# A change to a kernel

A Trainium2 kernel in Tile. Each change is traced through the code before it is run; then its result is given, and at the end why.

## The inputs

From the reference program:

~~~python
D_MODEL = 1024
BATCH = 1
SEQ = 2048
DEPTH = 2
GRID_W = 64
CTX_LEN = 256
EPS = 1e-6
N_DIR = 2
CONV_K = 3
SSD_HEADS = 6
SSD_HEAD_DIM = 64
SSD_GROUPS = 2
SSD_HPG = SSD_HEADS // SSD_GROUPS
SSD_STATE = 64
SSD_CHUNK = 128
SSD_WIDTH = SSD_HEADS * SSD_HEAD_DIM
GDN_HEADS = 4
GDN_HEAD_DIM = 64
GDN_CHUNK = 64
GDN_WIDTH = GDN_HEADS * GDN_HEAD_DIM
ATTN_Q_HEADS = 6
ATTN_KV_HEADS = 2
ATTN_GROUP = ATTN_Q_HEADS // ATTN_KV_HEADS
ATTN_HEAD_DIM = 64
ATTN_WIDTH = ATTN_Q_HEADS * ATTN_HEAD_DIM
ATTN_KV_WIDTH = ATTN_KV_HEADS * ATTN_HEAD_DIM
ATTN_BLOCK = 128
ROPE_THETA = 10000.0
D_MIX = SSD_WIDTH + GDN_WIDTH + ATTN_WIDTH
CONV_SPLITS = (SSD_WIDTH, SSD_GROUPS * SSD_STATE, SSD_GROUPS * SSD_STATE, GDN_WIDTH, GDN_WIDTH, GDN_WIDTH)
CONV_DIM = sum(CONV_SPLITS)
PROJ_SPLITS = (CONV_DIM, SSD_WIDTH, N_DIR * SSD_HEADS, GDN_WIDTH, N_DIR * GDN_HEADS, N_DIR * GDN_HEADS,
               ATTN_WIDTH, ATTN_KV_WIDTH, ATTN_KV_WIDTH, ATTN_WIDTH)
def setup_inputs(seed: int = 0) -> dict:
    key = jax.random.key(seed)
    ks = jax.random.split(key, 24)
    f32 = jnp.float32
    def nrm(k, shape, s):
        return jax.random.normal(k, shape, f32) * s
    def dt_bias_init(k, shape):
        dt = jnp.exp(jax.random.uniform(k, shape, f32, math.log(1e-3), math.log(1e-1)))
        return dt + jnp.log(-jnp.expm1(-dt))
    return {
        'x': nrm(ks[0], (BATCH, SEQ, D_MODEL), 1.0),
        'c': nrm(ks[1], (BATCH, D_MODEL), 1.0),
        'ctx': nrm(ks[2], (BATCH, CTX_LEN, D_MODEL), 1.0),
        'c_ctx': nrm(ks[3], (D_MODEL,), 1.0),
        'norm_w': 1.0 + nrm(ks[4], (DEPTH, D_MODEL), 0.02),
        'w_mod': nrm(ks[5], (DEPTH, D_MODEL, 3 * D_MODEL), D_MODEL ** -0.5),
        'b_mod': nrm(ks[6], (DEPTH, 3 * D_MODEL), 0.01),
        'w_in': nrm(ks[7], (DEPTH, D_MODEL, PROJ_DIM), D_MODEL ** -0.5),
        'conv_w': nrm(ks[8], (DEPTH, CONV_K, CONV_DIM), CONV_K ** -0.5),
        'conv_b': nrm(ks[9], (DEPTH, CONV_DIM), 0.01),
        'ssd_A_log': jnp.log(jax.random.uniform(ks[10], (DEPTH, N_DIR, SSD_HEADS), f32, 1.0, 16.0)),
        'ssd_dt_bias': dt_bias_init(ks[11], (DEPTH, N_DIR, SSD_HEADS)),
        'ssd_D': 1.0 + nrm(ks[12], (DEPTH, SSD_HEADS), 0.1),
        'ssd_norm_w': 1.0 + nrm(ks[13], (DEPTH, SSD_WIDTH), 0.02),
        'gdn_A_log': jnp.log(jax.random.uniform(ks[14], (DEPTH, N_DIR, GDN_HEADS), f32, 1.0, 16.0)),
        'gdn_dt_bias': dt_bias_init(ks[15], (DEPTH, N_DIR, GDN_HEADS)),
        'gdn_norm_w': 1.0 + nrm(ks[16], (DEPTH, GDN_HEAD_DIM), 0.02),
        'q_norm_w': 1.0 + nrm(ks[17], (DEPTH, ATTN_HEAD_DIM), 0.02),
        'k_norm_w': 1.0 + nrm(ks[18], (DEPTH, ATTN_HEAD_DIM), 0.02),
        'w_out': nrm(ks[19], (DEPTH, D_MIX, D_MODEL), D_MIX ** -0.5),
    }
def setup_inputs(seed=0):
    import zlib
    import numpy as np
    out = dict(_drawn_inputs(seed))
    spreads = {}
    factors = {'ctx': 3.143,
     'norm_w': 3.513,
     'b_mod': 3.564,
     'conv_b': 8.0,
     'ssd_D': 22.448,
     'ssd_norm_w': 14.906,
     'gdn_norm_w': 8.0,
     'q_norm_w': 8.0,
     'k_norm_w': 8.0}
    for name, (base, spread) in spreads.items():
        noise = np.random.default_rng([zlib.crc32(name.encode()), seed]).standard_normal(out[name].shape)
        drawn = base * np.exp(spread * noise) if base else spread * noise
        out[name] = jnp.asarray(drawn.astype(out[name].dtype))
    for name, factor in factors.items():
        out[name] = (out[name] * factor).astype(out[name].dtype)
    return out
~~~

## The kernel

This version passes the check below. Parts that the changes do not touch are left out, as marked.

~~~python
from contextlib import ExitStack
import numpy as np
import concourse.bass as bass
import concourse.tile as tile
from concourse import mybir
from concourse._compat import with_exitstack
F32 = mybir.dt.float32
F32R = mybir.dt.float32r
AF = mybir.ActivationFunctionType
ALU = mybir.AluOpType
AX = mybir.AxisListType
PSUM = bass.MemoryType.PSUM
DRAM = bass.MemoryType.DRAM
P = 128
D = 1024
KD = D // P
LC, LX = 256, 2048
NTOK = LC + LX
NT = NTOK // P
TC = LC // P
DEPTH = 2
EPS = 1e-6
# ... lines 23 to 30 left out
GT = 768
def rev(t):
    return TC - 1 - t if t < TC else NT + TC - 1 - t
def _consts():
    k = np.arange(P)
    kk, ii = k[:, None], k[None, :]
    same = (kk // 64) == (ii // 64)
    loc = np.arange(64)[None, :]
    kl = kk % 64
    parts = dict(
        ident=np.eye(P),
        suf=kk > ii, sub=kk < ii, lef=kk <= ii, geb=kk >= ii,
        guf=(kk > ii) & same, gub=(kk < ii) & same, glef=(kk <= ii) & same, ggeb=(kk >= ii) & same,
        cle=kl <= loc, cge=kl >= loc, clt=kl < loc, cgt=kl > loc,
        ones=np.ones((P, P)),
        par=(kk // 64) == np.arange(2)[None, :],
        two=(kk % 2) == np.arange(2)[None, :],
# ... lines 48 to 54 left out
    return off, np.concatenate(arrs, axis=1)
# ... lines 56 to 68 left out
def hybrid_kernel(ctx, tc, x, c, ctx_in, c_ctx, norm_w, w_mod, b_mod, w_in, conv_w, conv_b, ssd_A_log,
# ... lines 70 to 73 left out
    lay = ctx.enter_context(tc.tile_pool(reuse_waits="tile", name="lay", bufs=2))
    dram = ctx.enter_context(tc.tile_pool(name="dram", bufs=1, space=DRAM))
# ... lines 76 to 79 left out
    def cc(n):
        o, w = C_OFF[n]
        return cst[:, o:o + w]
    ident = cc("ident")
# ... lines 84 to 87 left out
    def rsqrt(out_ap, in_ap, n):
        nc.gpsimd.tensor_tensor(out=out_ap, in0=in_ap, in1=mhalf[:, :n], op=ALU.pow)
    sch = const.tile([P, KD, 4], F32R, name="sch")
    with tc.tile_pool(reuse_waits="tile", name="ini", bufs=1) as ini:
# ... lines 92 to 100 left out
    zn_d = dram.tile([NT, P, 640], F32, name="zn_d")
    zt_d = dram.tile([384, NTOK], F32, name="zt_d")
    qt_d = dram.tile([P, HQ, NTOK], F32, name="qt_d")
    pre_d = dram.tile([NT, P, 4, 4, 64], F32, name="pre_d")
# ... lines 105 to 110 left out
    o_d = dram.tile([NT, P, 256], F32, name="o_d")
# ... lines 112 to 114 left out
    mx_d = dram.tile([D, NTOK], F32, name="mx_d")
# ... lines 116 to 126 left out
    def layer_tiles():
        lv = lay.tile([P, 80], F32, name="lv")
# ... lines 129 to 132 left out
    def layer_vectors(l, L, ps=None):
        lv = L[0]
        with ExitStack() as vx:
# ... lines 136 to 147 left out
            pt = ps("ptv")
# ... lines 149 to 152 left out
    def layer_rows(l, L):
        lv, mod, rowv, qkw = L
# ... lines 155 to 161 left out
    def modulation(l, L, ps=None, parts=(0, 1), hook=None, wmp=None):
        lv, mod, rowv, qkw = L
# ... lines 164 to 166 left out
        with ExitStack() as vx:
# ... lines 168 to 172 left out
            for nb in (0, 2, 1, 3, 4, 5):
# ... lines 174 to 196 left out
                if nb < 4:
                    pt = ps("pmt")[:, 0:8]
                    for j in range(4):
                        nc.tensor.matmul(pt[:, 2 * j:2 * j + 2], mr[:, j * P:(j + 1) * P], two, start=True, stop=True)
                    mt = mod[nb % 2][:, 4 * (nb // 2):4 * (nb // 2) + 4, :]
# ... lines 202 to 206 left out
                else:
                    pt = ps("pmt")[0:2, :]
# ... lines 209 to 214 left out
    for l in range(DEPTH):
        last = l == DEPTH - 1
        if l == 0:
            L = layer_tiles()
            def first():
# ... lines 220 to 224 left out
        lv, mod, rowv, qkw = L
# ... lines 226 to 231 left out
        with ExitStack() as ax:
            xp = ax.enter_context(tc.tile_pool(reuse_waits="tile", name="xp", bufs=2))
            npool = ax.enter_context(tc.tile_pool(reuse_waits="tile", name="np", bufs=2))
# ... lines 235 to 237 left out
            cp = ax.enter_context(tc.tile_pool(reuse_waits="tile", name="cp", bufs=2))
            ptr = ax.enter_context(tc.tile_pool(reuse_waits="tile", name="ptr", bufs=3, space=PSUM))
# ... lines 240 to 248 left out
            def qk_tile(t, ps, h0, nh):
                W = nh * 64
                sq = npool.tile([P, 5, 64], F32, name="qsq", tag="qsq", bufs=1)
                nc.scalar.activation(out=sq[:, :nh, :].rearrange("p h d -> p (h d)"), in_=ps[:, :W], func=AF.Square)
                ss = npool.tile([P, 2, 5], F32, name="qss")
# ... lines 254 to 287 left out
                for a, b in ((0, 3), (3, 5)):
                    pt = ptr.tile([P, 4, P], F32R, name="ptq", tag="pt")
# ... lines 290 to 301 left out
            def prep(t0, tb):
                j = 1 if t0 + tb < TC else 0
                xs = []
                for u in range(2):
                    t = t0 + tb + u
                    xt = xp.tile([P, D], F32, name="xt", bufs=2)
                    nc.sync.dma_start(xt, src_tile(l, t))
                    sq = xp.tile([P, D], F32, name="sq", bufs=1)
                    ss = xp.tile([P, 2], F32, name="ss", bufs=4)
# ... lines 311 to 317 left out
                for k2 in range(KD // 2):
                    pt = ptr.tile([P, 2, 256], F32, name="pt")
# ... lines 320 to 346 left out
            for g, (t0, ntl) in enumerate(GRP):
                for bi, (kind, c0, w, arg) in enumerate(blocks):
# ... lines 349 to 394 left out
                    else:
                        for m in range(w // P):
                            ch = c0 // P + m
# ... lines 398 to 430 left out
                            if kind == "t":
                                nc.gpsimd.tensor_copy(halo[:, ch, :], raw[:, 768:770])
                                n0 = GT if g < 2 else GT + 1
# ... lines 434 to 448 left out
                                else:
                                    b0 = t0 * P - 1
                                    nc.sync.dma_start(cv_d[r0, b0:b0 + n0], th[:, :n0])
        with ExitStack() as bx:
# ... lines 453 to 459 left out
            def banks(nx, n):
                psx.close()
                psg[:] = [nx and psx.enter_context(tc.tile_pool(reuse_waits="tile", name="ps_x", bufs=nx, space=PSUM)),
                          psx.enter_context(tc.tile_pool(reuse_waits="tile", name="ps_g", bufs=n, space=PSUM)), 0]
            def slot(name):
                return psg[1].tile([P, 512], F32, name=name, tag="g")
# ... lines 466 to 499 left out
            def unit_main(h, q0, qn, k0t, k1t, st, sp=()):
# ... lines 501 to 503 left out
                pend = []
                def pv():
# ... lines 506 to 511 left out
                for kt in range(k0t, k1t):
                    ks = slice(kt * P, (kt + 1) * P)
                    pt = aslot("pst")
# ... lines 515 to 568 left out
            def attention():
# ... lines 570 to 572 left out
                mb = [unit_max(*un, st) for un, st in zip(big, sb)]
# ... lines 574 to 619 left out
            gp = gpx.enter_context(tc.tile_pool(reuse_waits="tile", name="gp", bufs=1))
            gqx = ExitStack()
            gq = gqx.enter_context(tc.tile_pool(reuse_waits="tile", name="gq", bufs=1))
            ot0 = TC if last else 0
# ... lines 624 to 631 left out
            kdc = gp.tile([P, NT, 2, 4], F32, name="kdc")
            dsc = gp.tile([P, NT, 2, 4], F32, name="dsc")
            def gating():
                with tc.tile_pool(reuse_waits="tile", name="gw", bufs=1) as gw:
                    xg = gw.tile([P, NT, 20], F32, name="xg")
                    nc.vector.tensor_tensor(out=xg, in0=gates[:, :, 0:20], in1=rowv[:, None, 0:20].to_broadcast([P, NT, 20]), op=ALU.add)
                    e = gw.tile([P, NT, 20], F32, name="e")
                    nc.scalar.activation(out=e, in_=xg, func=AF.Abs)
                    nc.scalar.activation(out=e, in_=e, func=AF.Exp, scale=-1.0)
                    u = gw.tile([P, NT, 20], F32, name="u")
                    nc.vector.tensor_scalar(out=u, in0=e, scalar1=2.0, scalar2=None, op0=ALU.add)
# ... lines 643 to 646 left out
                    w = gw.tile([P, NT * 20], F32, name="w")
                    nc.vector.tensor_tensor(out=w, in0=uf, in1=uf, op=ALU.mult)
                    p_ = gw.tile([P, NT * 20], F32, name="p_")
                    nc.vector.tensor_scalar(out=p_, in0=w, scalar1=1.0 / 17.0, scalar2=None, op0=ALU.mult)
                    for q in (15, 13, 11, 9, 7, 5, 3):
                        nc.vector.scalar_tensor_tensor(out=p_, in0=p_, scalar=1.0 / q, in1=w, op0=ALU.add, op1=ALU.mult)
                    nc.vector.scalar_tensor_tensor(out=p_, in0=p_, scalar=1.0, in1=uf, op0=ALU.add, op1=ALU.mult)
                    nc.vector.tensor_scalar(out=xf, in0=xf, scalar1=0.0, scalar2=None, op0=ALU.max)
                    nc.vector.scalar_tensor_tensor(out=sp.rearrange("p a b -> p (a b)"), in0=p_, scalar=2.0, in1=xf,
                                                   op0=ALU.mult, op1=ALU.add)
                    na = gw.tile([P, 20], F32, name="na")
                    nc.scalar.activation(out=na, in_=rowv[:, 20:40], func=AF.Exp)
                    nc.vector.tensor_scalar(out=na, in0=na, scalar1=-1.0, scalar2=None, op0=ALU.mult)
                    nc.vector.tensor_tensor(out=al, in0=sp, in1=na[:, None, :].to_broadcast([P, NT, 20]), op=ALU.mult)
                    nc.scalar.copy(out=alh, in_=al)
                    nc.vector.tensor_tensor(out=all_, in0=al, in1=alh.bitcast(F32), op=ALU.subtract)
                    nc.scalar.activation(out=be, in_=gates[:, :, 20:28], func=AF.Tanh, scale=0.5)
                    nc.vector.tensor_scalar(out=be, in0=be, scalar1=0.5, scalar2=0.5, op0=ALU.mult, op1=ALU.add)
                    def sums(mask, o, n):
                        pa = slot("pa")
                        nc.tensor.matmul(pa[:, 0:NT * n], mask, al[:, :, o:o + n], start=True, stop=True)
                        return pa[:, 0:NT * n].rearrange("p (t h) -> p t h", h=n)
                    eg = gw.tile([P, NT, 8], F32, name="eg")
                    for d, (m, m2) in enumerate((("glef", "guf"), ("ggeb", "gub"))):
                        ds_ = slice(4 * d, 4 * d + 4)
# ... lines 672 to 678 stand in the diff
                            if dst is eg_d:
                                nc.vector.tensor_copy(bi_.rearrange("p (h t) -> p h t", h=4), src[:, :, 4 * d:4 * d + 4].rearrange("p t h -> p h t"))
                            else:
                                nc.vector.tensor_copy(bi_.rearrange("p (t h) -> p t h", h=4), src[:, :, 4 * d:4 * d + 4])
                            pb = slot("pb")
                            nc.tensor.transpose(pb[0:72, 0:P], bi_, ident)
                            bt = gw.tile([72, P], F32, name="bt", bufs=2)
                            nc.vector.tensor_copy(bt, pb[0:72, 0:P])
                            if dst is eg_d:
                                nc.sync.dma_start(dst[d].rearrange("h t n -> (h t) n"), bt)
                            else:
                                for b in range(4):
                                    nc.sync.dma_start(dst[d, :, b % 2, b // 2], bt[:, 32 * b:32 * b + 32])
                    for ch in range(2):
# ... lines 693 to 699 stand in the diff
                        pv = sums(cc("ones"), o, 6)
                        for g in range(2):
                            hs = slice(g * 64, g * 64 + 64)
                            nc.scalar.activation(out=etg[hs, :, d, :], in_=pv[hs, :, 3 * g:3 * g + 3], func=AF.Exp)
                    nc.vector.tensor_tensor(out=dtd, in0=dtd, in1=sp[:, :, 0:12], op=ALU.mult)
            def ssd_states(S):
                with tc.tile_pool(reuse_waits="tile", name="sw1", bufs=2) as sw:
                    nc.gpsimd.memset(S[:, 0, :, :], 0.0)
                    for t in range(NT):
                        xb = sw.tile([P, 4, P], F32, name="xb")
                        nc.sync.dma_start(xb, cv_d[0:512, t * P:(t + 1) * P].rearrange("(m p) n -> p m n", p=P))
                        pt = slot("pt")
                        for m in range(4):
                            nc.tensor.transpose(pt[:, m * P:(m + 1) * P], xb[:, m, :], ident)
                        xn = sw.tile([P, 6, 64], F32, name="xn")
                        nc.scalar.copy(out=xn.rearrange("p h d -> p (h d)"), in_=pt[:, 0:384])
                        bn = sw.tile([P, P], F32, name="bn")
                        nc.vector.tensor_copy(bn, pt[:, 384:512])
                        if t >= ot0:
# ... lines 719 to 721 left out
                        nc.vector.tensor_tensor(out=xd[:, 1], in0=xn, in1=dtd[:, rev(t), 6:12, None].to_broadcast([P, 6, 64]), op=ALU.mult)
                        pst = slot("pst")
# ... lines 724 to 727 left out
                        if t < NT - 1:
                            nc.scalar.copy(out=S[:, t + 1, 0, :], in_=pst[:, 0:192])
                        if rev(t) < NT - 1:
                            nc.vector.tensor_copy(S[:, rev(t) + 1, 1, :], pst[:, 192:384])
                    for p in range(NT - 1):
                        tm = sw.tile([P, 6, 64], F32, name="tm", bufs=1)
                        nc.vector.tensor_tensor(out=tm, in0=S[:, p].rearrange("p a (h d) -> p (a h) d", d=64),
                                                in1=etg[:, p].rearrange("p a h -> p (a h)")[:, :, None].to_broadcast([P, 6, 64]), op=ALU.mult)
                        sv = S[:, p + 1].rearrange("p a n -> p (a n)")
                        nc.vector.tensor_tensor(out=sv, in0=sv, in1=tm.rearrange("p h d -> p (h d)"), op=ALU.add)
            def ssd_out(S):
                with tc.tile_pool(reuse_waits="tile", name="sw2", bufs=2) as sw:
                    def front(t):
                        tr = rev(t)
# ... lines 742 to 745 left out
                        zz = sw.tile([P, 384], F32, name="zz")
                        nc.sync.dma_start(zz, zn_d[t, :, 0:384])
                        m1 = sw.tile([P, 6, P], F32, name="m1")
                        nc.gpsimd.tensor_tensor(out=m1, in0=cc("geb")[:, None, :].to_broadcast([P, 6, P]),
# ... lines 750 to 758 left out
                        for g in range(2):
                            hs = slice(g * 64, g * 64 + 64)
# ... lines 761 to 787 left out
                    def middle(t, xn, zz, wq, yf, y2):
# ... lines 789 to 791 left out
                        nc.vector.tensor_tensor(out=yf, in0=py[:, 0:384], in1=yf, op=ALU.add)
                        nc.gpsimd.tensor_tensor(out=yf, in0=yf, in1=zz, op=ALU.mult)
                        sq = sw.tile([P, 2], F32, name="sq")
                        nc.scalar.activation(out=y2, in_=yf, func=AF.Square, accum_out=sq[:, 0:1])
                        nc.vector.tensor_scalar(out=sq[:, 0:1], in0=sq[:, 0:1], scalar1=1.0 / 384, scalar2=4 * EPS, op0=ALU.mult, op1=ALU.add)
                        rsqrt(sq[:, 1:2], sq[:, 0:1], 1)
                        nc.vector.tensor_scalar(out=yf, in0=yf, scalar1=sq[:, 1:2], scalar2=None, op0=ALU.mult)
                        return t, yf
                    def back(t, yf):
                        pt = slot("pt")
                        mt = sw.tile([P, 3, P], F32, name="mt", bufs=1)
                        for m in range(3):
                            nc.tensor.transpose(pt[:, m * P:(m + 1) * P], yf[:, m * P:(m + 1) * P], ident)
                        for m in range(3):
                            nc.scalar.activation(out=mt[:, m, :], in_=pt[:, m * P:(m + 1) * P], func=AF.Copy, scale=lv[:, 76 + m:77 + m])
                        nc.sync.dma_start(mx_d[0:384, t * P:(t + 1) * P].rearrange("(m p) n -> p m n", p=P), mt)
                    cur = front(ot0)
                    for t in range(ot0, NT):
                        mid = middle(*cur)
                        if t + 1 < NT:
                            cur = front(t + 1)
# ... lines 813 to 815 left out
            def bcm(n):
                return cc(n)[:, None, :].to_broadcast([P, 4, 64])
            def gdn_pre(rq, tiles, gw):
                def front(t):
                    tr = rev(t)
                    tsl = slice(t * P, (t + 1) * P)
                    wo_ = t >= ot0
                    kq = gw.tile([P, 2, 2, P], F32, name="kq")
                    kv_ = gw.tile([P, 4, P], F32, name="kv_")
                    nc.sync.dma_start(kv_, cv_d[896:1408, tsl].rearrange("(m p) n -> p m n", p=P))
                    if wo_:
                        nc.sync.dma_start(kq[:, 1], cv_d[640:896, tsl].rearrange("(m p) n -> p m n", p=P))
                    nq = 4 if wo_ else 0
                    pt = slot("ptg")
                    if wo_:
                        for m in range(2):
                            nc.tensor.transpose(pt[:, m * P:(m + 1) * P], kq[:, 1, m, :], ident)
                    for m in range(2):
                        nc.tensor.transpose(pt[:, 256 + m * P:384 + m * P], kv_[:, m, :], ident)
                    sq = gw.tile([P, 8, 64], F32, name="sqg")
                    c0 = 256 - nq * 64
                    nc.scalar.activation(out=sq[:, 4 - nq:8, :].rearrange("p h d -> p (h d)"), in_=pt[:, c0:512], func=AF.Square)
                    ss = gw.tile([P, 2, 8], F32, name="ssg")
                    nc.vector.tensor_reduce(ss[:, 0, 4 - nq:8], sq[:, 4 - nq:8, :], axis=AX.X, op=ALU.add)
# ... lines 840 to 846 stand in the diff
                    rg = gw.tile([P, 2, 2, 4, 64], F32R, name="rg")
                    for i, (m_, r_, c_) in enumerate((("cle", t, 12), ("cge", tr, 16))):
                        for a, av in enumerate((alh, all_)):
                            nc.gpsimd.tensor_tensor(out=rg[:, i, a], in0=bcm(m_), in1=bch(av[:, r_, c_:c_ + 4].bitcast(F32)), op=ALU.mult)
                    pd = slot("pdg")
                    for i, m_ in enumerate(("guf", "gub")):
                        for a in range(2):
                            nc.tensor.matmul(pd[:, 0:256], maskr[m_], rg[:, i, a].rearrange("p h n -> p (h n)"), start=(i + a == 0), stop=(i + a == 2))
                    ee = gw.tile([P, 4, 64], F32, name="eeg")
                    nc.scalar.activation(out=ee.rearrange("p h n -> p (h n)"), in_=pd[:, 0:256], func=AF.Exp)
                    return t, kq, kv_, pre, ee
                def back(t, kq, kv_, pre, ee):
                    tsl = slice(t * P, (t + 1) * P)
                    wo_ = t >= ot0
                    pv = slot("ptv")
                    for m in range(2):
                        nc.tensor.transpose(pv[:, m * P:(m + 1) * P], kv_[:, 2 + m, :], ident)
                        nc.tensor.transpose(pv[:, 256 + m * P:384 + m * P], pre[:, 3, 2 * m:2 * m + 2, :].rearrange("p h d -> p (h d)"), ident)
                    nc.scalar.copy(out=pre[:, 2].rearrange("p h d -> p (h d)"), in_=pv[:, 0:256])
                    nc.scalar.copy(out=kq[:, 0].rearrange("p m n -> p (m n)"), in_=pv[:, 256:512])
                    nk = 2 if wo_ else 1
                    nc.sync.dma_start(kt_d[0:nk * 256, tsl].rearrange("(m p) n -> p m n", p=P), kq[:, 0:nk].rearrange("p k m n -> p (k m) n"))
                    for a in range(2):
                        pg = slot("pg")
                        hs = slice(a * 64, a * 64 + 64)
                        for ch in range(2):
                            cs = slice(ch * 64, ch * 64 + 64)
                            for m in range(2):
                                nk = 2 if wo_ else 1
                                nc.tensor.matmul(pg[cs, m * P:m * P + nk * 64], kq[hs, 0, m, cs], kq[hs, 0:nk, m, cs],
# ... lines 877 to 883 left out
                    k0 = 0 if wo_ else 1
                    nc.sync.dma_start(pre_d[t, :, k0:4], pre[:, k0:4])
# ... lines 886 to 889 left out
                cur = front(tiles[0])
                for i, t in enumerate(tiles):
                    prv = cur
                    if i + 1 < len(tiles):
                        cur = front(tiles[i + 1])
                    back(*prv)
            def gdn_solve(t0, ntl):
                np_ = ntl * 16
                with tc.tile_pool(reuse_waits="tile", name="gs", bufs=1, side="right") as gs:
                    N = gs.tile([P, 32, 32], F32, name="N")
                    B = gs.tile([P, 2, 32], F32, name="B")
                    X = gs.tile([P, 2, 32, 32], F32, name="X")
                    tm = gs.tile([P, 2, 256], F32, name="tmg")
                    nc.sync.dma_start(N[:np_].rearrange("p j i -> p (j i)"), cd_d[t0:t0 + ntl].rearrange("t a c h j i -> (t a c h) (j i)"))
                    for d in range(2):
                        nc.sync.dma_start(X[:, d].rearrange("p a b -> p (a b)"), eye_in)
# ... lines 906 to 908 left out
                    nc.vector.tensor_tensor(out=N[:np_], in0=N[:np_], in1=B[:np_, 0, :, None].to_broadcast([np_, 32, 32]), op=ALU.mult)
                    for m in range(31, 0, -1):
                        n = 32 - m
                        tv = tm[:np_, 0, 0:m * n].rearrange("p (a b) -> p a b", b=n)
                        nc.vector.tensor_tensor(out=tv, in0=N[:np_, 0:m, m:m + 1].to_broadcast([np_, m, n]),
                                                in1=X[:np_, 0, m:m + 1, m:32].to_broadcast([np_, m, n]), op=ALU.mult)
                        nc.vector.tensor_tensor(out=X[:np_, 0, 0:m, m:32], in0=X[:np_, 0, 0:m, m:32], in1=tv, op=ALU.subtract)
                    for m in range(31):
                        n, r = m + 1, 31 - m
                        tv = tm[:np_, 1, 0:r * n].rearrange("p (a b) -> p a b", b=n)
                        nc.gpsimd.tensor_tensor(out=tv, in0=M[:np_, m + 1:32, m:m + 1].to_broadcast([np_, r, n]),
                                            in1=X[:np_, 1, m:m + 1, 0:n].to_broadcast([np_, r, n]), op=ALU.mult)
                        nc.gpsimd.tensor_tensor(out=X[:np_, 1, m + 1:32, 0:n], in0=X[:np_, 1, m + 1:32, 0:n], in1=tv, op=ALU.subtract)
                    for d, T in enumerate((N, M)):
                        nc.vector.tensor_tensor(out=X[:np_, d], in0=X[:np_, d], in1=B[:np_, d:d + 1, :].to_broadcast([np_, 32, 32]), op=ALU.mult)
# ... lines 924 to 929 stand in the diff
                b0 = (slice(64, 96), slice(32, 64))
# ... lines 931 to 947 stand in the diff
                        xu = xf[u % 2]
                        xt = gw.tile([P, 2, 4, 32], F32, name="xt_")
                        kq = gw.tile([P, 2, 4, P], F32, name="kqc")
                        er = gw.tile([P, 4, P], F32, name="er")
                        acv = gw.tile([P, 2, 4, 4, 64], F32, name="acv")
                        k0 = 0 if want_o else 1
# ... lines 954 to 961 stand in the diff
                            nc.sync.dma_start(xt[b0[d]].rearrange("p c h i -> p (c h) i"), xd_d[d, 1, td, d].rearrange("c h j i -> j (c h) i"))
# ... lines 963 to 1094 stand in the diff
                    gdn_solve(t0, ntl)
            with tc.tile_pool(reuse_waits="tile", name="sr", bufs=1) as sr:
                S = sr.tile([P, NT, 2, 192], F32, name="S")
                ssd_states(S)
                ssd_out(S)
            gqx.close()
            att = attention()
            for _ in range(8):
                next(att)
            banks(0, 4)
            gdn_chain(rq)
            for _ in att:
                pass
            gpx.close()
            splx.close()
# ... lines 1110 to 1114 left out
            def load_mix(t):
                ts = slice(t * P, (t + 1) * P)
                parts = []
                for c, (k0, k1) in enumerate(((0, 5), (5, 8))):
                    pl_ = (dp0, dp)[c]
                    mt = pl_.tile([P, k1 - k0, P], F32, name=f"mt{c}", bufs=1)
                    nc.sync.dma_start(mt, mx_d[k0 * P:k1 * P, ts].rearrange("(k p) n -> p k n", p=P))
                    if c == 1:
# ... lines 1123 to 1130 left out
                        nc.vector.scalar_tensor_tensor(out=mt, in0=mt, scalar=0.5, in1=zs, op0=ALU.mult, op1=ALU.mult)
                    mh = pl_.tile([P, k1 - k0, P], F32R, name=f"mh{c}")
                    nc.scalar.copy(out=mh, in_=mt)
                    ml = pl_.tile([P, k1 - k0, P], F32R, name=f"ml{c}")
                    nc.vector.tensor_tensor(out=ml, in0=mt, in1=mh.bitcast(F32), op=ALU.subtract)
                    parts += [(mh[:, k], ml[:, k]) for k in range(k1 - k0)]
                return parts
            def project(ps, mix, n):
                for k, (mh, ml) in enumerate(mix):
                    for i, (a, w) in enumerate(((mh, woh), (mh, wol), (ml, woh))):
                        nc.tensor.matmul(ps, a, w[k][:, n * 512:n * 512 + 512],
                                         start=(k == 0 and i == 0), stop=(k == KD - 1 and i == 2))
            def finish(t, pss):
                if t in (ot0, TC):
                    gate[:] = [dp0.tile([P, D], F32, name="gate", bufs=1)]
                    nc.sync.dma_start(gate[0], gt_d[l, int(t < TC):int(t < TC) + 1, :].to_broadcast([P, D]))
                xt = dpool[0].tile([P, D], F32, name="xtd", tag="ws")
# ... lines 1148 to 1157 left out
            pend, ahead = [], next_layer()
# ... lines 1159 to 1181 left out
        if not last:
            L = Ln[0]
# ... lines 1184 to 1206 left out
~~~

## The check

Each version is built for the chip and then run in the instruction-level simulator with its race detector on. The run must end, and the outputs must be finite and agree with the reference within bounds. A version can fail by a data race, a semaphore race, a deadlock, NaN or inf, wrong values, a read of memory that it has not written, or a refusal by the build. The simulator fills memory that was never written with NaN and refuses most reads of bytes that still belong to an earlier tile. Tile gives a tile its slot at its first write; tiles of one tag take their slots in the order in which the code first writes them, while other ready work may be reordered; a deadlock over slots is found when the kernel is built.

## Change 1, to the kernel above

~~~diff
--- before.py
+++ after.py
@@ -672,7 +672,7 @@
                         nc.scalar.activation(out=eg[:, :, ds_], in_=sums(cc(m), 12 + 4 * d, 4), func=AF.Exp)
                         pk = sums(cc(m2), 12 + 4 * d, 4)
                         for c in range(2):
-                            nc.scalar.activation(out=kdc[(1 - d) * 64:(2 - d) * 64, :, c, :], in_=pk[c * 64:c * 64 + 64], func=AF.Exp)
+                            nc.scalar.activation(out=kdc[(1 - d) * 64:(2 - d) * 64, :, 1 - c if d else c, :], in_=pk[c * 64:c * 64 + 64], func=AF.Exp)
                     for src, dst in ((be, be_d), (eg, eg_d)):
                         for d in range(2):
                             bi_ = gw.tile([P, 72], F32, name="bi_", bufs=2)
@@ -693,7 +693,7 @@
                         pv = sums(cc("par")[:, ch:ch + 1].to_broadcast([P, P]), 12, 8)
                         for d in range(2):
                             hs = slice(d * 64, d * 64 + 64)
-                            nc.scalar.activation(out=dsc[hs, :, ch, :], in_=pv[hs, :, 4 * d:4 * d + 4], func=AF.Exp)
+                            nc.scalar.activation(out=dsc[hs, :, 1 - ch if d else ch, :], in_=pv[hs, :, 4 * d:4 * d + 4], func=AF.Exp)
                     for d, (m, m2, o) in enumerate((("lef", "suf", 0), ("geb", "sub", 6))):
                         nc.scalar.activation(out=ecum[:, :, o:o + 6], in_=sums(cc(m), o, 6), func=AF.Exp)
                         nc.scalar.activation(out=dtd[:, :, o:o + 6], in_=sums(cc(m2), o, 6), func=AF.Exp)
@@ -840,7 +840,8 @@
                     nc.vector.tensor_scalar(out=ss[:, 0, 4 - nq:8], in0=ss[:, 0, 4 - nq:8], scalar1=EPS, scalar2=None, op0=ALU.add)
                     rsqrt(ss[:, 1, 4 - nq:8], ss[:, 0, 4 - nq:8], 4 + nq)
                     if wo_:
-                        nc.vector.tensor_scalar(out=rq[:, t, :], in0=ss[:, 1, 0:4], scalar1=0.125, scalar2=None, op0=ALU.mult)
+                        nc.vector.tensor_scalar(out=rq[:, 0, t, :], in0=ss[:, 1, 0:4], scalar1=0.125, scalar2=None, op0=ALU.mult)
+                        nc.gpsimd.tensor_copy(rq[:, 1, rev(t), :], rq[:, 0, t, :])
                     pre = gw.tile([P, 4, 4, 64], F32, name="pre")
                     nc.vector.tensor_tensor(out=pre[:, 3], in0=pt[:, 256:512].rearrange("p (h d) -> p h d", d=64),
                                             in1=ss[:, 1, 4:8, None].to_broadcast([P, 4, 64]), op=ALU.mult)
@@ -924,6 +925,9 @@
                         nc.vector.tensor_copy(T[:np_], X[:np_, d].rearrange("p a b -> p b a"))
                         for k, src in enumerate((X[:np_, d], T[:np_])):
                             nc.sync.dma_start(xd_d[d, k, t0:t0 + ntl].rearrange("t a c h j i -> (t a c h) (j i)"), src.rearrange("p j i -> p (j i)"))
+            def behind(mm, prev):
+                tc.add_manual_dep(mm.ins, prev.ins.name, mybir.DependencyInfo(
+                    mybir.DependencyClass.NoSync, mybir.DependencyReason.DATA), reason="order")
             def gdn_chain(rq):
                 dk = (slice(0, 64), slice(64, 128))
                 tk = (slice(64, 128), slice(0, 64))
@@ -931,17 +935,27 @@
                 b1 = (slice(96, 128), slice(0, 32))
                 c0 = (slice(0, 32), slice(32, 64))
                 c1 = (slice(32, 64), slice(0, 32))
-                cS = (slice(0, 64), slice(64, 128))
-                cO = (slice(64, 128), slice(0, 64))
                 with ExitStack() as gx:
                     gr = gx.enter_context(tc.tile_pool(reuse_waits="tile", name="gr2", bufs=1))
                     gw = gx.enter_context(tc.tile_pool(reuse_waits="tile", name="gw2", bufs=2))
                     xf = [gr.tile([P, 2, 4, 64], F32, name=f"xf{i}") for i in range(2)]
                     for i in range(2):
                         nc.gpsimd.memset(xf[i], 0.0)
-                    Z = [gw.tile([P, 4, 64], F32, name=f"Z{d}") for d in range(2)]
+                    S = gw.tile([P, 4, 64], F32, name="Sc")
+                    nc.gpsimd.memset(S, 0.0)
+                    msk = gr.tile([P, 64], F32, name="msk")
+                    rqr = gr.tile([P, NT, 2, 4], F32, name="rqr")
                     for d in range(2):
-                        nc.gpsimd.memset(Z[d], 0.0)
+                        nc.gpsimd.tensor_copy(msk[tk[d]], cc(("cle", "cge")[d])[tk[d]])
+                        for i in range(2):
+                            c = 1 - i if d else i
+                            nc.gpsimd.tensor_copy(rqr[tk[d], ot0:, i, :], rq[c * 64:c * 64 + 64, d, ot0:])
+                    def by_chunk(d, dram2, tile3, store=False):
+                        v = dram2.rearrange("(c p) x -> p c x", c=2)
+                        for i in ((slice(0, 2),) if d == 0 else (0, 1)):
+                            j = i if d == 0 else 1 - i
+                            a, b_ = tile3[tk[d], i], v[:, j]
+                            nc.sync.dma_start(b_, a) if store else nc.sync.dma_start(a, b_)
                     def prep(u):
                         tl = (u, rev(u))
                         want_o = u >= ot0
@@ -954,8 +968,7 @@
                         for d in range(2):
                             td = tl[d]
                             tsl = slice(td * P, (td + 1) * P)
-                            pw = pre_d[td].rearrange("(c p) k h n -> p c k (h n)", c=2)
-                            nc.sync.dma_start(acv[tk[d], :, k0:4].rearrange("p c k h n -> p c (k h n)"), pw[:, :, k0:4].rearrange("p c k x -> p c (k x)"))
+                            by_chunk(d, pre_d[td, :, k0:4].rearrange("p k h n -> p (k h n)"), acv[:, :, k0:4].rearrange("p c k h n -> p c (k h n)"))
                             for a, bb, cx in ((d, b0, c0), (1 - d, b1, c1)):
                                 nc.sync.dma_start(xu[bb[d], :, :, cx[d]].rearrange("p c h i -> p (c h) i"),
                                                   xd_d[d, 0, td, a].rearrange("c h j i -> j (c h) i"))
@@ -963,132 +976,125 @@
                             nk = 2 if want_o else 1
                             nc.sync.dma_start(kq[dk[d], 0:nk].rearrange("p k h n -> p (k h) n"), kt_d[0:nk * 256, tsl].rearrange("(h p) n -> p h n", p=64))
                             nc.sync.dma_start(er[dk[d]], eg_d[d:d + 1, :, u].to_broadcast([64, 4, P]))
-                        wb = gw.tile([P, 2, 2, 4, P], F32, name="wb")
                         nc.vector.tensor_tensor(out=kq[:, 0], in0=kq[:, 0], in1=er, op=ALU.mult)
-                        for d in range(2):
-                            nc.gpsimd.tensor_tensor(out=wb[dk[d], d, :, :, cS[d]].rearrange("p c h n -> p (c h) n"),
-                                                    in0=cc("ident")[dk[d], None, dk[d]].to_broadcast([64, 8, 64]),
-                                                    in1=dsc[dk[d], u].rearrange("p c h -> p (c h)")[:, :, None].to_broadcast([64, 8, 64]), op=ALU.mult)
-                            nc.gpsimd.tensor_tensor(out=wb[tk[d], d, :, :, cS[d]], in0=acv[tk[d], :, 3],
-                                                    in1=kdc[tk[d], u, :, :, None].to_broadcast([64, 2, 4, 64]), op=ALU.mult)
-                            if want_o:
-                                nc.gpsimd.tensor_tensor(out=wb[dk[d], d, :, :, cO[d]], in0=kq[dk[d], 1].rearrange("p h (c n) -> p c h n", c=2),
-                                                        in1=er[dk[d]].rearrange("p h (c n) -> p c h n", c=2), op=ALU.mult)
-                                nc.vector.tensor_tensor(out=wb[tk[d], d, :, :, cO[d]], in0=acv[tk[d], :, 0],
-                                                        in1=cc("cle" if d == 0 else "cge")[tk[d], None, None, :].to_broadcast([64, 2, 4, 64]), op=ALU.mult)
+                        kdw = gw.tile([P, 2, 4, 64], F32, name="kdw")
+                        nc.gpsimd.tensor_tensor(out=kdw, in0=acv[:, :, 3], in1=kdc[:, u, :, :, None].to_broadcast([P, 2, 4, 64]), op=ALU.mult)
+                        if want_o:
+                            nc.gpsimd.tensor_tensor(out=kq[:, 1], in0=kq[:, 1], in1=er, op=ALU.mult)
+                            nc.vector.tensor_tensor(out=acv[:, :, 0], in0=acv[:, :, 0], in1=msk[:, None, None, :].to_broadcast([P, 2, 4, 64]), op=ALU.mult)
                         pv = slot("pv")
                         pvv = pv[:, 0:256].rearrange("p (c h n) -> p c h n", c=2, h=4)
-                        for d in range(2):
-                            for c in range(2):
-                                for h in range(4):
-                                    nc.tensor.matmul(pvv[b1[d], c, h, :], acv[b0[d], c, 1, h, c1[d]], xt[b0[d], c, h, :],
+                        for c in range(2):
+                            for h in range(4):
+                                for d in range(2):
+                                    nc.tensor.matmul(pvv[b1[d], c, h, :], acv[b0[d], 1 - c if d else c, 1, h, c1[d]], xt[b0[d], c, h, :],
                                                      start=True, stop=True, tile_position=(b0[d].start, b1[d].start))
                         vt = gw.tile([P, 2, 4, 32], F32, name="vt")
                         for d in range(2):
                             nc.scalar.activation(out=vt[b1[d]], in_=pvv[b1[d]], func=AF.Copy, scale=-1.0)
                         pzv = pv[:, 256:512].rearrange("p (c h n) -> p c h n", c=2, h=4)
-                        for d in range(2):
-                            for c in range(2):
-                                for h in range(4):
+                        for c in range(2):
+                            for h in range(4):
+                                for d in range(2):
                                     nc.tensor.matmul(pzv[b0[d], c, h, :], vt[b1[d], c, h, :], xu[b1[d], c, h, c1[d]],
                                                      start=True, stop=True, tile_position=(b1[d].start, b0[d].start))
                         for d in range(2):
                             nc.scalar.copy(out=xu[b0[d], :, :, c1[d]], in_=pzv[b0[d]])
-                        return xu, kq, acv, wb
-                    def step(u, Z, xu, kq, acv, wb):
+                        return xu, kq, acv, kdw
+                    def step(u, S, xu, kq, acv, kdw):
                         tl = (u, rev(u))
                         want_o = u >= ot0
                         second = (u >= 1) if u < TC else (u >= TC + (NT - TC) // 2)
-                        ox = None
+                        ox = op_ = None
                         if want_o:
-                            ox = [gw.tile([P, 4, 64], F32, name=f"ox{d}") for d in range(2)]
-                            op_ = None
+                            ox = gw.tile([P, 2, 4, 64], F32, name="ox")
                             if second:
                                 op_ = gw.tile([P, 2, 256], F32, name="op_", bufs=1)
                                 for d in range(2):
-                                    nc.sync.dma_start(op_[:, d], o_d[tl[d]])
+                                    by_chunk(d, o_d[tl[d]], op_)
                         for s in range(2):
-                            cd = (s, 1 - s)
-                            cp = (nc.scalar.copy, nc.vector.tensor_copy)
-                            pp = [None, None]
-                            pb_ = slot("p")
-                            for d in range(2):
-                                pp[d] = pb_[:, 256 * d:256 * d + 256].rearrange("p (h n) -> p h n", n=64)
-                                for h in range(4):
-                                    nc.tensor.matmul(pp[d][tk[d], h, :], kq[dk[d], 0, h, cd[d] * 64:cd[d] * 64 + 64], Z[d][dk[d], h, :],
-                                                     start=True, stop=True)
-                            r = [None, None]
-                            for d in range(2):
-                                r[d] = gw.tile([P, 4, 64], F32, name=f"r{d}")
-                                nc.vector.tensor_tensor(out=r[d][tk[d]], in0=acv[tk[d], cd[d], 2], in1=pp[d][tk[d]], op=ALU.subtract)
-                            pb_ = slot("p")
-                            for d in range(2):
-                                pp[d] = pb_[:, 256 * d:256 * d + 256].rearrange("p (h n) -> p h n", n=64)
-                                for h in range(4):
-                                    nc.tensor.matmul(pp[d][tk[d], h, :], xu[tk[d], cd[d], h, :], r[d][tk[d], h, :], start=True, stop=True)
-                            for d in range(2):
-                                cp[d](out=Z[d][tk[d]], in_=pp[d][tk[d]])
-                            Zn = [None, None]
-                            pb_ = slot("p")
-                            for d in range(2):
-                                pp[d] = pb_[:, 256 * d:256 * d + 256].rearrange("p (h n) -> p h n", n=64)
-                                Zn[d] = gw.tile([P, 4, 64], F32, name=f"Z{d}")
-                                m = slice(0, P) if want_o else cS[d]
-                                for h in range(4):
-                                    nc.tensor.matmul(pp[d][m, h, :], wb[:, d, cd[d], h, m], Z[d][:, h, :], start=True, stop=True)
-                            for d in range(2):
-                                cp[d](out=Zn[d][dk[d]], in_=pp[d][dk[d]])
-                                if want_o:
-                                    hc = slice(cd[d] * 64, cd[d] * 64 + 64)
-                                    cp[d](out=ox[d][hc], in_=pp[d][tk[d]])
-                            Z = Zn
+                            cs = [slice(c * 64, c * 64 + 64) for c in (s, 1 - s)]
+                            pab = slot("p")
+                            pa = pab[:, 0:256].rearrange("p (h n) -> p h n", n=64)
+                            pb = pab[:, 256:512].rearrange("p (h n) -> p h n", n=64)
+                            for h in range(4):
+                                for d in range(2):
+                                    nc.tensor.matmul(pa[tk[d], h, :], kq[dk[d], 0, h, cs[d]], S[dk[d], h, :], start=True, stop=True)
+                            sd = gw.tile([P, 4, 64], F32, name="sd")
+                            nc.gpsimd.tensor_tensor(out=sd, in0=S, in1=dsc[:, u, s, :, None].to_broadcast([P, 4, 64]), op=ALU.mult)
+                            r = gw.tile([P, 4, 64], F32, name="r")
+                            nc.vector.tensor_tensor(out=r, in0=acv[:, s, 2], in1=pa, op=ALU.subtract)
+                            po_ = want_o and slot("p")[:, 0:256].rearrange("p (h n) -> p h n", n=64)
+                            prev = None
+                            for h in range(4):
+                                for d in range(2 if want_o else 0):
+                                    mm = nc.tensor.matmul(po_[tk[d], h, :], kq[dk[d], 1, h, cs[d]], S[dk[d], h, :], start=(h == 0), stop=False)
+                                    if prev is not None:
+                                        behind(mm, prev)
+                                    prev = mm
+                                for d in range(2):
+                                    mm = nc.tensor.matmul(pb[tk[d], h, :], xu[tk[d], (s, 1 - s)[d], h, :], r[tk[d], h, :], start=True, stop=True)
+                                    if prev is not None:
+                                        behind(mm, prev)
+                                    prev = mm
+                            V = gw.tile([P, 4, 64], F32, name="Vc")
+                            nc.scalar.copy(out=V, in_=pb)
+                            pc = slot("p")[:, 0:256].rearrange("p (h n) -> p h n", n=64)
+                            for h in range(4):
+                                for d in range(2):
+                                    nc.tensor.matmul(pc[dk[d], h, :], kdw[tk[d], s, h, :], V[tk[d], h, :], start=True, stop=True)
+                                for d in range(2 if want_o else 0):
+                                    nc.tensor.matmul(po_[tk[d], h, :], acv[tk[d], s, 0, h, :], V[tk[d], h, :], start=False, stop=(h == 3))
+                            Sn = gw.tile([P, 4, 64], F32, name="Sc")
+                            nc.vector.tensor_tensor(out=Sn, in0=sd, in1=pc, op=ALU.add)
+                            if want_o:
+                                nc.scalar.copy(out=ox[:, s], in_=po_)
+                            S = Sn
                         if want_o and not second:
                             for d in range(2):
-                                nc.sync.dma_start(o_d[tl[d]], ox[d].rearrange("p h n -> p (h n)"))
+                                by_chunk(d, o_d[tl[d]], ox.rearrange("p c h n -> p c (h n)"), store=True)
                             ox = None
-                        return Z, ox and (ox, op_)
+                        return S, None if ox is None else (ox, op_)
+                    def out(u, ox, op_):
+                        tl = (u, rev(u))
+                        zz = gw.tile([P, 2, 4, 64], F32, name="zzg")
+                        for d, t in enumerate(tl):
+                            by_chunk(d, zn_d[t, :, 384:640], zz.rearrange("p c h n -> p c (h n)"))
+                        ss = gw.tile([P, 2, 8], F32, name="sso")
+                        sq = gw.tile([P, 8, 64], F32, name="sqo")
+                        rf = rqr[:, u].rearrange("p a b -> p (a b)")
+                        nc.gpsimd.tensor_tensor(out=ox.rearrange("p c h n -> p c (h n)"), in0=op_, in1=ox.rearrange("p c h n -> p c (h n)"), op=ALU.add)
+                        nc.scalar.activation(out=sq, in_=ox.rearrange("p c h n -> p (c h) n"), func=AF.Square)
+                        nc.vector.tensor_reduce(ss[:, 0], sq, axis=AX.X, op=ALU.add)
+                        nc.vector.tensor_tensor(out=ss[:, 0], in0=ss[:, 0], in1=rf, op=ALU.mult)
+                        nc.vector.tensor_tensor(out=ss[:, 0], in0=ss[:, 0], in1=rf, op=ALU.mult)
+                        nc.vector.tensor_scalar(out=ss[:, 0], in0=ss[:, 0], scalar1=1.0 / 64, scalar2=EPS, op0=ALU.mult, op1=ALU.add)
+                        rsqrt(ss[:, 1], ss[:, 0], 8)
+                        nc.vector.tensor_tensor(out=ss[:, 1], in0=ss[:, 1], in1=rf, op=ALU.mult)
+                        zf = zz.rearrange("p c h n -> p (c h) n")
+                        nc.gpsimd.tensor_tensor(out=zf, in0=zf, in1=ss[:, 1, :, None].to_broadcast([P, 8, 64]), op=ALU.mult)
+                        nc.vector.tensor_tensor(out=ox, in0=ox, in1=zz, op=ALU.mult)
+                        pt = slot("pto")
+                        for c in range(2):
+                            for m in range(2):
+                                nc.tensor.transpose(pt[:, (2 * c + m) * P:(2 * c + m + 1) * P], ox[:, c, 2 * m:2 * m + 2, :].rearrange("p h n -> p (h n)"), ident)
+                        mt = gw.tile([P, 2, 2, P], F32, name="mto")
+                        nc.scalar.activation(out=mt.rearrange("p c m n -> p (c m n)"), in_=pt, func=AF.Copy, scale=lv[:, 79:80])
+                        for d, t in enumerate(tl):
+                            for c in range(2):
+                                n0 = t * P + (1 - c if d else c) * 64
+                                nc.sync.dma_start(mx_d[384:640, n0:n0 + 64].rearrange("(m p) n -> p m n", p=P), mt[:, c, :, tk[d]])
                     pend = None
                     nxt = prep(0)
                     for u in range(NT):
                         cur, nxt = nxt, prep(u + 1) if u + 1 < NT else None
-                        Z, ox = step(u, Z, *cur)
+                        S, ox = step(u, S, *cur)
                         if pend is not None:
-                            gdn_out(*pend, rq, gw)
-                        pend = (u, ox) if ox is not None else None
-                    gdn_out(*pend, rq, gw)
-            def gdn_out(u, oxs, rq, gw):
-                ox, op_ = oxs
-                tl = (u, rev(u))
-                zz = gw.tile([P, 2, 4, 64], F32, name="zzg")
-                ss = gw.tile([P, 2, 2, 4], F32, name="sso")
-                rt = gw.tile([P, 2, 4], F32, name="rto")
-                for d, t in enumerate(tl):
-                    nc.sync.dma_start(zz[:, d], zn_d[t, :, 384:640].rearrange("p (h d) -> p h d", d=64))
-                    nc.gpsimd.tensor_tensor(out=ox[d], in0=op_[:, d].rearrange("p (h n) -> p h n", n=64), in1=ox[d], op=ALU.add)
-                    nc.gpsimd.tensor_copy(rt[:, d], rq[:, t, :])
-                    sq = gw.tile([P, 4, 64], F32, name="sqo")
-                    nc.scalar.activation(out=sq, in_=ox[d], func=AF.Square)
-                    nc.vector.tensor_reduce(ss[:, 0, d, :], sq, axis=AX.X, op=ALU.add)
-                rf = rt.rearrange("p a b -> p (a b)")
-                s0 = ss[:, 0].rearrange("p a b -> p (a b)")
-                s1 = ss[:, 1].rearrange("p a b -> p (a b)")
-                nc.vector.tensor_tensor(out=s0, in0=s0, in1=rf, op=ALU.mult)
-                nc.vector.tensor_tensor(out=s0, in0=s0, in1=rf, op=ALU.mult)
-                nc.vector.tensor_scalar(out=s0, in0=s0, scalar1=1.0 / 64, scalar2=EPS, op0=ALU.mult, op1=ALU.add)
-                rsqrt(s1, s0, 8)
-                nc.vector.tensor_tensor(out=s1, in0=s1, in1=rf, op=ALU.mult)
-                pt = slot("pto")
-                for d in range(2):
-                    nc.gpsimd.tensor_tensor(out=zz[:, d], in0=zz[:, d], in1=ss[:, 1, d, :, None].to_broadcast([P, 4, 64]), op=ALU.mult)
-                    nc.vector.tensor_tensor(out=ox[d], in0=ox[d], in1=zz[:, d], op=ALU.mult)
-                    for m in range(2):
-                        nc.tensor.transpose(pt[:, (2 * d + m) * P:(2 * d + m + 1) * P], ox[d][:, 2 * m:2 * m + 2, :].rearrange("p h n -> p (h n)"), ident)
-                mt = gw.tile([P, 4, P], F32, name="mto")
-                nc.scalar.activation(out=mt.rearrange("p m n -> p (m n)"), in_=pt, func=AF.Copy, scale=lv[:, 79:80])
-                for d, t in enumerate(tl):
-                    nc.sync.dma_start(mx_d[384:640, t * P:(t + 1) * P].rearrange("(m p) n -> p m n", p=P), mt[:, 2 * d:2 * d + 2])
+                            out(*pend)
+                        pend = (u, *ox) if ox is not None else None
+                    out(*pend)
             gating()
-            rq = gp.tile([P, NT, 4], F32, name="rq")
+            rq = gp.tile([P, 2, NT, 4], F32, name="rq")
             with tc.tile_pool(reuse_waits="tile", name="gw1", bufs=2, side="right") as gw:
                 for t0, ntl in ((0, 2), (2, 8), (10, 8)):
                     gdn_pre(rq, range(t0, t0 + ntl), gw)
~~~

### Trace

1. Hunks in order.
- `kdc` and `dsc`: the chunk index becomes step order (`1 - c if d else c`).
- `rq` grows to [P, 2, NT, 4]; GpSimd copies `rq[:, 0, t]` into `rq[:, 1, rev(t)]`.
- New helper `behind`, a NoSync edge between matmuls.
- `Z0`/`Z1` become one `S` (tag "Sc"); new `msk`, `rqr`, `by_chunk`.
- `prep`: `acv` is loaded by `by_chunk`, `wb` is replaced by `kdw`, and the `pvv` and `pzv` loops put `d` innermost.
- `step`: three PSUM slots per `s` (`pab`, `po_`, `pc`, tag "g"); new `sd`, `r`, `V`, `Sn`, `ox`.
- `gdn_out` becomes `out`, with both directions on partition halves.

2. Are `kdc` and `dsc` indexed consistently? `kdc` for d=0 lands on 64:128 = `tk[0]`, for d=1 on 0:64 = `tk[1]`, with chunk c at index 1-c for d=1. `by_chunk` puts chunk j=1-i at index i for d=1, so `kdw = acv[:, :, 3] * kdc[:, u]` pairs equal chunks. `dsc` for direction d sits on `hs` = `dk[d]`, where `S` keeps direction d; `sd` reads index s, which is chunk 1-s for d=1. Both agree.

3. Is `rq` written before `rqr` reads it? rev(0)=1, rev(1)=0, rev(2)=17, rev(10)=9, rev(17)=2. With `ot0`=2, t in 2..17 maps onto 2..17, so `rq[:, 1, ot0:]` is fully written. `rqr[tk[1], u, i]` holds chunk 1-i of tile rev(u). `out` runs only for u >= ot0, inside the written range. The copies move between partition halves (d=0, i=0 reads 0:64 and writes 64:128); the Trainium skill does not say whether a GpSimd copy may shift its start partition, so this stays open.

4. `msk` and `acv`. `msk[64:128]` is `cle` and `msk[0:64]` is `cge`, the masks of the removed code. With `k0`=1 slot 0 of `acv` stays unwritten, and both its readers sit under `want_o`. `pvv` reads `acv[..., 1 - c if d else c, 1]` against `xt` in true chunk order, which restores the match.

5. The recurrence. `pa[tk[d]]` = k·S, `r` = v − `pa`, `pb` = X·r, `Sn` = `sd` + `pc`. `pa` and `pb` are written on both halves before their full-height reads. `xu` is read at `(s, 1 - s)[d]`, the true chunk. `kq[:, 1] *= er` reproduces the removed `cO` block. Each VectorE op has one PSUM input; GpSimd touches only SBUF.

6. Written-bits of `po_`. `start=(h == 0)` holds once per d, on disjoint quadrants (64:128 and 0:64) of a bank of its own. That first matmul clears the bits; h=1..3 find their columns clear and overwrite; the second group with `start=False` adds. `pb` and `pc` start their groups in other banks. The sum is right.

7. Slots. Tag "g" has 4 banks after `banks(0, 4)`. Within one s, `pab` and `po_`, then `po_` and `pc`, are live together, two of four. `pv` of the next `prep` is written earlier in code order and is released by ScalarE copies that need nothing from `step`. `pto` follows and is released by one activation. Tag "Sc" has 2 slots: `Sn` of s=0 takes the second; `Sn` of s=1 needs the first `S` released, whose readers all belong to s=0. `ox` has 2 slots: at u=11 `ox`(10) is pending, and `out(10)` follows `step(11)`. `op_` has one slot: the load for u=11 waits for the GpSimd add in `out(10)`, as in the passing code, and that add needs only `step(10)`. No cycle appears.

8. Row tiles in `pvv` and `pzv`. The Trainium skill, page "PSUM — Partial Sum Buffer", states that different row tiles must not reach one bank at the same time and that software must keep them apart; the measured collision is per bank and quadrant. Tile gives two TensorE instructions queue order only. In `pvv`, d=0 has rows 64:96 and writes quadrant 3; d=1 has rows 32:64 and writes quadrant 0. These are different row tiles in one bank but different quadrants. The passing loop has this same pair adjacent once, at the change of d, with no wait between, so this pairing across quadrants is already accepted by the check; the new order only repeats it. `pzv` writes quadrants 2 and 1 and waits for `vt`.

9. Row tiles in `pab`. `pa` d=0: rows `dk[0]`=0:64, output 64:128. `pb` d=0: rows `tk[0]`=64:128, output 64:128 of the same bank. That is a different row tile on the same quadrants. `pb` reads `r`, which VectorE writes after reading all of `pa`, so a semaphore chain closes it. `pc` d=0 has rows 64:128 and output 0:64, d=1 the opposite: disjoint quadrants.

10. Row tiles in `po_`. First group: d=0 rows 0:64, output 64:128; d=1 rows 64:128, output 0:64. Second group: d=0 `acv[tk[0]]` rows 64:128, output 64:128; d=1 rows 0:64, output 0:64. Each quadrant is therefore written from two row tiles, on the same bytes. Is a completed wait between them? The second group reads `V`, copied from all of `pb` by ScalarE, which waits for the last `pb` matmul (h=3, d=1). The chain of `behind` fixes the issue order po_(0,0), po_(0,1), pb(0,0), pb(0,1), up to pb(3,1), so every first-group matmul is issued before that last `pb`. The page "TensorE: Matmul & The Clock Gate" states that matmuls start and finish in program order, so the semaphore of pb(3,1) implies the first group has finished. `behind(mm, prev)` closes it, including the edge from po_(3,1) to pb(3,0).

11. Neighbours across tiles. po_(h,1) and pb(h,0) both use rows 64:128 and different banks. A reused bank is handed on only after its ScalarE or VectorE reader ends.

12. DRAM round trip. At u=2, d=0 stores tile 2 and d=1 tile 17, in token order through `by_chunk(store=True)`. At u=10, tl=(10, 9): tile 10 was stored at u=9 by d=1 and tile 9 at u=9 by d=0. At u=17, tl=(17, 2), both stored at u=2. For the context, u=0 stores tiles 0 and 1 and u=1 loads 1 and 0. `op_` and `zz` are filled on both halves and both indices.

13. `out` layout. Each transpose gives [(h n), 128 tokens] at column (2c+m)·128; `mt[:, c, :, tk[d]]` selects direction d and goes to token offset (1−c if d else c)·64. The scale `lv[:, 79:80]` stays per partition. SBUF shrinks, since `wb` at 8 KiB per slot is removed.

14. Weighing. No printed line yields a certain fault. The riskiest new access is the second accumulation into `po_` from another row tile, ordered through `V` and the `behind` chain; if the detector does not follow that order, a PSUM race would be reported. The partition-shifting `rqr` copies and the denser alternation of row tiles are lesser risks. The forecast is a pass.

Verdict before the run: it passes the check (chance of passing: 66 in 100).

### Result

The version passed the check. It also gave the right result on a Trainium2 chip.

## Why change 1 passed

A near version failed with a data race:

~~~text
PsumBankConflict: PSUM bank conflict (core 0): PE WRITE(p_12923) and the earlier PE WRITE(p_12923) both use PSUM bank 5, partitions 64-95, and nothing orders them: the earlier instruction is PE instruction #5882 and engine PE is only synchronized with PE instructions through #5881. PSUM collision: two Tensor Engine matmuls from different row tiles (stationary operands at SBUF partitions 0 and 64, tiling mode 64x64) write the same PSUM bank quadrant (partitions 64-127 and 64-127) without ordering. The PE array runs different row tiles of one tiling mode concurrently; on trn2 this is NRT error 1004 (PSUM_COLLISION) at 4 or more fp32 columns per matmul and silently wrong sums at 1-2 columns.
[cut]
~~~

From that version to this one:

~~~diff
--- before.py
+++ after.py
@@ -950,5 +950,5 @@
                         for i in range(2):
                             c = 1 - i if d else i
-                            nc.gpsimd.tensor_copy(rqr[tk[d], :, i, :], rq[c * 64:c * 64 + 64, d])
+                            nc.gpsimd.tensor_copy(rqr[tk[d], ot0:, i, :], rq[c * 64:c * 64 + 64, d, ot0:])
                     def by_chunk(d, dram2, tile3, store=False):
                         v = dram2.rearrange("(c p) x -> p c x", c=2)
@@ -1026,15 +1026,16 @@
                             nc.vector.tensor_tensor(out=r, in0=acv[:, s, 2], in1=pa, op=ALU.subtract)
                             po_ = want_o and slot("p")[:, 0:256].rearrange("p (h n) -> p h n", n=64)
-                            first = [None, None]
+                            prev = None
                             for h in range(4):
-                                for d in range(2):
-                                    mb = nc.tensor.matmul(pb[tk[d], h, :], xu[tk[d], (s, 1 - s)[d], h, :], r[tk[d], h, :], start=True, stop=True)
                                 for d in range(2 if want_o else 0):
                                     mm = nc.tensor.matmul(po_[tk[d], h, :], kq[dk[d], 1, h, cs[d]], S[dk[d], h, :], start=(h == 0), stop=False)
-                                    behind(mm, mb)
-                                    if h:
-                                        behind(mm, first[d])
-                                    else:
-                                        first[d] = mm
+                                    if prev is not None:
+                                        behind(mm, prev)
+                                    prev = mm
+                                for d in range(2):
+                                    mm = nc.tensor.matmul(pb[tk[d], h, :], xu[tk[d], (s, 1 - s)[d], h, :], r[tk[d], h, :], start=True, stop=True)
+                                    if prev is not None:
+                                        behind(mm, prev)
+                                    prev = mm
                             V = gw.tile([P, 4, 64], F32, name="Vc")
                             nc.scalar.copy(out=V, in_=pb)
~~~

The weak place is `po_`. For d=0, partitions 64:128 are written first with `kq[dk[d], 1, h, cs[d]]` (rows 0:64), then with `acv[tk[d], s, 0, h, :]` (rows 64:128): two row tiles on one bank and quadrant. The Trainium skill, page "PSUM — Partial Sum Buffer", says software must keep such writes apart. The message states the same rule.

The chain `behind(mm, prev)` issues all eight first-group `po_` matmuls before the last `pb` matmul. `nc.scalar.copy(out=V, in_=pb)` waits for that matmul, and the second group reads `V`. Matmuls finish in program order (page "TensorE: Matmul & The Clock Gate"), so this wait covers the first group.

In the near version `behind(mm, mb)` put each pair of `po_` matmuls after the `pb` pair of the same h. The h=3 pair therefore followed the last `pb` and fell outside the wait. The message fits this: synchronization reaches #5881, the earlier write is #5882, stationary operands sit at partitions 0 and 64, and the output is 64-127. The likely pair is the h=3, d=0 first-group matmul and a d=0 second-group matmul into `po_`.

The trace in hindsight. Step 10 decided it, by the real cause: two row tiles on each quadrant of `po_`, closed through `V` and the `behind` chain. One phrase in step 7 is too broad: the ScalarE copies that release `pv` "need nothing from `step`". `xf` has two tiles, so `prep(u + 1)` overwrites the one that `step(u - 1)` reads, and the copy into `xu` must wait for that earlier step; nothing of `step(u)` is needed, so no cycle follows. Step 7 took four banks from `banks(0, 4)` while most of `attention()` and all of `aslot` are left out, so any use they make of tag "g" could not be counted; the run found no deadlock. Step 8 leaned on the passing loop's pairing. The result settles step 3's open doubt: the partition-shifting `rqr` copies built and gave the right result on the chip. It also settles step 14's doubt: the detector followed the order through `V`.

To carry over. When one PSUM accumulation gets its two groups from stationary operands on different partition halves, check that every first-group matmul is issued before the matmul whose completion the second group waits on, including the last loop trip.
